# A change to a kernel

A Trainium2 kernel in Tile for eight cores. Each change is traced through the code before it is run; then its result is given, and at the end why.

## The inputs

From the reference program:

~~~python
D_MODEL = 1024
BATCH = 1
SEQ = 512
DEPTH = 1
HEAD_DIM = 64
A_HEADS = 8
A_WIDTH = A_HEADS * HEAD_DIM
DECAY_LORA = 64
ICLR_LORA = 64
GATE_LORA = 160
GN_EPS = 64e-5
B_HEADS = 8
B_WIDTH = B_HEADS * HEAD_DIM
MOBA_BLOCK = 256
MOBA_TOP_K = 3
MOBA_Q_CHUNK = 16
FFN_HIDDEN = ((8 * D_MODEL // 3 + 255) // 256) * 256
RMS_EPS = 1e-6
SHIFT_WIDTH = 3 * A_WIDTH + DECAY_LORA + ICLR_LORA + GATE_LORA
PROJ_WIDTH = SHIFT_WIDTH + 3 * B_WIDTH + 2 * D_MODEL
kernel_name = "hybrid_rwkv7_moba_gated_block"
_drawn_inputs = setup_float32
def setup_float32(seed: int = 0) -> dict:
    key = jax.random.key(0)
    ks = jax.random.split(key, 22)
    L = DEPTH
    f32 = jnp.float32
    def nrm(k, shape, scale):
        return jax.random.normal(k, shape, f32) * scale
    return {
        "x": nrm(ks[0], (BATCH, SEQ, D_MODEL), 1.0),
        "norm_mix_g": 1.0 + nrm(ks[1], (L, D_MODEL), 0.02),
        "w_in": nrm(ks[2], (L, D_MODEL, PROJ_WIDTH), D_MODEL ** -0.5),
        "mu_shift": jax.random.uniform(ks[3], (L, SHIFT_WIDTH), f32),
        "w0": jax.random.uniform(ks[4], (L, A_WIDTH), f32, -6.0, 0.0),
        "w_decay_up": nrm(ks[5], (L, DECAY_LORA, A_WIDTH), 0.5 * DECAY_LORA ** -0.5),
        "a0": nrm(ks[6], (L, A_WIDTH), 0.5),
        "w_iclr_up": nrm(ks[7], (L, ICLR_LORA, A_WIDTH), ICLR_LORA ** -0.5),
        "w_gate_up": nrm(ks[8], (L, GATE_LORA, A_WIDTH), GATE_LORA ** -0.5),
        "k_k": 0.85 + nrm(ks[9], (L, A_WIDTH), 0.05),
        "k_a": 1.0 + nrm(ks[10], (L, A_WIDTH), 0.05),
        "r_k": nrm(ks[11], (L, A_HEADS, HEAD_DIM), 0.1),
        "ln_x_w": 1.0 + nrm(ks[12], (L, A_WIDTH), 0.02),
        "ln_x_b": nrm(ks[13], (L, A_WIDTH), 0.02),
        "w_up_a": nrm(ks[14], (L, A_WIDTH, D_MODEL), A_WIDTH ** -0.5),
        "w_up_b": nrm(ks[15], (L, B_WIDTH, D_MODEL), B_WIDTH ** -0.5),
        "w_o": nrm(ks[16], (L, D_MODEL, D_MODEL), D_MODEL ** -0.5),
        "norm_ffn_g": 1.0 + nrm(ks[17], (L, D_MODEL), 0.02),
        "w_ffn_in": nrm(ks[18], (L, D_MODEL, 2 * FFN_HIDDEN), D_MODEL ** -0.5),
        "w_ffn_out": nrm(ks[19], (L, FFN_HIDDEN, D_MODEL), FFN_HIDDEN ** -0.5),
        "norm_final_g": 1.0 + nrm(ks[20], (D_MODEL,), 0.02),
    }
def setup_float32(seed=0):
    import zlib
    import numpy as np
    out = dict(_drawn_inputs(seed))
    spreads = {}
    factors = {'norm_mix_g': 3.801,
     'w_decay_up': 7.212,
     'k_k': 27.079,
     'k_a': 3.041,
     'ln_x_w': 61.998,
     'ln_x_b': 59.278,
     'norm_ffn_g': 11.659,
     'norm_final_g': 8.763}
    for name, (base, spread) in spreads.items():
        noise = np.random.default_rng([zlib.crc32(name.encode()), seed]).standard_normal(out[name].shape)
        drawn = base * np.exp(spread * noise) if base else spread * noise
        out[name] = __import__('jax').numpy.asarray(drawn.astype(out[name].dtype))
    for name, factor in factors.items():
        out[name] = (out[name] * factor).astype(out[name].dtype)
    return out
def setup_inputs():
    return {k: jnp.asarray(v).astype(jnp.bfloat16) for k, v in setup_float32(0).items()}
~~~

## The kernel

This version passes the check below. Parts that the changes do not touch are left out, as marked.

~~~python
import contextlib
import ml_dtypes
import numpy as np
import concourse.bass as bass
from concourse import mybir
BF = mybir.dt.bfloat16
F = mybir.dt.float32
ALU = mybir.AluOpType
ACT = mybir.ActivationFunctionType
KAPPA = 0.5 * float(np.exp(-0.5))
GROUPS = [list(range(8))]
def input_shard_spec():
    eight = ("core_a", "core_b", "hbm")
    spec = {"x": (None, eight, None), "w_ffn_out": (None, eight, None), "r_k": (None, eight, None)}
    for n in ("w0", "a0", "k_k", "k_a", "ln_x_w", "ln_x_b"):
        spec[n] = (None, eight)
    for n in ("w_decay_up", "w_iclr_up"):
        spec[n] = (None, None, eight)
    return spec
def _consts():
    p = np.arange(128)
    c = {}
    c["ident"] = np.eye(128)
    same = (p[:, None] // 64) == (p[None, :] // 64)
    s, t = p[:, None], p[None, :]
    l21 = same & (s % 64 < 32) & (t % 64 >= 32)
    tt, ss = p[:, None] % 32, np.arange(32)[None, :]
    lv = []
    for b in (1, 2, 4, 8, 16):
        lv.append((tt // (2 * b) == ss // (2 * b)) & (tt % (2 * b) >= b) & (ss % (2 * b) < b))
    lev1T = (tt // 2 == ss // 2) & (ss % 2 >= 1) & (tt % 2 < 1)
    c["lev01"] = np.concatenate([lv[0], lev1T], 1)
    c["lev"] = np.concatenate(lv[1:], 1)
    c["i32"] = tt == ss
    c["mMD"] = np.concatenate([same & (s < t), same & (s <= t)], 1)
    c["mLE"] = np.concatenate([l21, same & (s <= t)], 1)
    c["neg_qk"] = np.where(p[None, :] > p[:, None], -1e20, 0.0)
    c["neg_kq"] = np.where(p[:, None] > p[None, :], -1e20, 0.0)
    sm = np.zeros((128, 2, 32))
    for k in range(2):
        for q in range(128):
            sm[q, k, k * 16 + q % 16] = 1.0
    c["sumM"] = sm.reshape(128, 64)
    c["pair"] = (p[:, None] % 32 == p[None, :] % 32) & same
    cols, off = {}, 0
    for k, v in c.items():
        cols[k] = (off, v.shape[1])
        off += v.shape[1]
    arr = np.concatenate([np.asarray(v, np.float32) for v in c.values()], 1).astype(ml_dtypes.bfloat16)
    return arr, cols
def kernel(tc, ins, outs):
    nc = tc.nc
    out = outs[0]
    pid = nc.sync.partition_id()
    with contextlib.ExitStack() as st:
        sb = st.enter_context(tc.sbuf_pool(name="sb", bufs=1))
        pp = st.enter_context(tc.psum_pool(name="pp", bufs=1))
        cnt = [0]
        def S(shape, dt=BF, name=None, tag=None, bufs=1):
            cnt[0] += 1
            nm = f"{name or 's'}_{cnt[0]}"
            return sb.tile(shape, dt, name=nm, tag=tag or nm, bufs=bufs)
        BUFS = {"pj": 3, "ch": 4, "tp": 1}
        def PM(tag, shape=(128, 512), dt=F):
            cnt[0] += 1
            return pp.tile(list(shape), dt, name=f"{tag}_{cnt[0]}", tag=tag, bufs=BUFS[tag])
        sync, act, dve, pe, pool = nc.sync, nc.scalar, nc.vector, nc.tensor, nc.gpsimd
        mm = pe.matmul
        def load(dst, src, **kw):
            sync.dma_start(out=dst, in_=src, **kw)
        def colv(ap):
            return ap.rearrange("(p o) -> p o", o=1)
        xt = S([64, 1024], name="xt")
# ... lines 74 to 78 left out
        def C(k):
            o, n = ccol[k]
            return cst[:, o : o + n]
# ... lines 82 to 86 left out
        def cols(base, n=64):
            return w_in[:, :, bass.ds(pid * n + base, n)]
        wl = S([128, 8, 128], name="wl")
        load(wl[:], w_in[:, :, 1536:1664])
        wkr = S([128, 8, 128], name="wkr")
        load(wkr[:, :, 0:64], cols(512))
        load(wkr[:, :, 64:128], cols(0))
        prm = S([128, 12], name="prm")
        prf = S([128, 12], F, name="prf")
        pool.memset(prm[:], 0.0)
        mu = ins["mu_shift"][0]
# ... lines 98 to 103 left out
        load(wda[64:128], ins["w_iclr_up"][0])
        man = tc.manual_schedule(engines={mybir.EngineType.PE, mybir.EngineType.Activation, mybir.EngineType.DVE, mybir.EngineType.Pool})
        man.__enter__()
        dz = S([128, 512], name="dz")
        dve.memset(dz[:, 0:256], 0.0)
        pool.memset(dz[:, 256:512], 0.0)
        wm = PM("pj")
        def warm(n, cols_=512):
            for _ in range(n):
                mm(wm[:, 0:cols_], dz[:, 0:128], dz[:, 0:cols_], start=True, stop=True)
        warm(7)
        halfneg = S([128, 4], F, name="halfneg")
        pool.memset(halfneg[:], -0.5)
        identf = S([128, 128], F, name="identf")
        pool.tensor_copy(identf[:], ident)
        onec = S([128, 1], name="onec")
        pool.memset(onec[:], 1.0)
        junk = S([64, 2, 512], BF, name="junk")
        ss1 = S([64, 2], F, name="ss1")
        act.activation(junk[:, 0, :], xt[:, 0:512], ACT.Square, scale=1.0 / 32, accum_out=ss1[:, 0:1])
        dve.scalar_tensor_tensor(junk[:, 1, :], xt[:, 512:1024], 1.0 / 1024, xt[:, 512:1024], ALU.mult, ALU.mult, accum_out=ss1[:, 1:2])
        ptx = PM("tp", (128, 8, 64), BF)
        for k in range(8):
            pe.transpose(ptx[:, k, :], xt[:, 128 * k : 128 * k + 128], ident[0:64, 0:64])
        ms1 = S([64, 1], F, name="ms1")
        dve.scalar_tensor_tensor(ms1[:], ss1[:, 1:2], 1e-6, ss1[:, 0:1], ALU.add, ALU.add)
        rs1 = S([64, 1], F, name="rs1")
        pool.tensor_tensor(rs1[:], ms1[:], halfneg[0:64, 0:1], ALU.pow)
        xg = S([128, 8, 64], F, name="xg")
        dve.tensor_tensor(xg[:], ptx[:], g1[:].unsqueeze(2).to_broadcast([128, 8, 64]), ALU.mult)
        xoT = S([128, 8, 64], name="xoT")
        act.copy(xoT[:], ptx[:])
        pbc = PM("ch", (128, 64))
        mm(pbc[:], rs1[:].to_broadcast([64, 128]), identf[0:64, 0:64])
        hTo = S([128, 8, 64], name="hTo")
        dve.tensor_tensor(hTo[:], xg[:], pbc[:].unsqueeze(1).to_broadcast([128, 8, 64]), ALU.mult)
        warm(17)
        hT = S([128, 9, 512], name="hT", tag="hT")
        def exchange(dst, src, **pat):
            with tc.collective(replica_groups=GROUPS, shared_outs=[dst], sems=1) as cc:
                (recv,) = cc.sems
                inc = cc.remote_dma_broadcast_einops(dst, src, remote_sem=recv, **pat)
                cc.wait_inc(recv, inc, acquire=[dst])
        exchange(hT[:, 1:9], hTo[:].rearrange("p k t -> p (k t)"), repeat="R p f -> S p R f")
        hTv = hT[:, 1:9].rearrange("p r (k t) -> p k r t", t=64)
        scr = S([1, 8], name="scr")
        dve.memset(hT[:, 0, :], 0.0)
        load(scr[:], hTo[0:1, 0, 0:8])
        wvv = S([128, 8, 128], name="wvv")
        wqk = S([128, 8, 128], name="wqk")
        load(wvv[:, :, 0:64], cols(1024))
        load(wvv[:, :, 64:128], cols(2848))
        lo = ccol["neg_qk"][0]
        load(cst[:, 128:lo], cdram[:, 128:lo])
        load(wqk[:, :, 0:64], cols(1824))
        load(wqk[:, :, 64:128], cols(2336))
        load(cst[:, lo:], cdram[:, lo:])
        pos = np.arange(512)
        al = np.zeros((8, 2, 512), np.float32)
        for h in range(8):
            al[h, 0] = (pos % 256) * 2.0 ** -(h + 1)
            al[h, 1] = (pos // 256) * 256 * 2.0 ** -(h + 1)
        aldram = nc.inline_tensor(al.astype(ml_dtypes.bfloat16), name="alibi")
        KA = S([128, 512], name="KA")
        QA = S([128, 512], name="QA")
        pool.memset(KA[64:128, :], 0.0)
        pool.memset(KA[64:65, :], 1.0)
        pool.memset(QA[64:128, :], 0.0)
        pool.memset(QA[96:98, :], 1.0)
        load(KA[96:98, :], aldram[bass.ds(pid, 1)].rearrange("o r t -> (o r) t"))
        rkc = S([64, 1], name="rkc")
        load(rkc[:], colv(ins["r_k"][0].flatten()))
        lnw = S([128, 64], name="lnw")
        lnb = S([128, 64], name="lnb")
        load(lnw[:], ins["ln_x_w"][0].partition_broadcast(128))
        load(lnb[:], ins["ln_x_b"][0].partition_broadcast(128))
        wgd = S([128, 8, 160], name="wgd")
        load(wgd[:], w_in[:, :, 1664:1824])
        mugd = S([128, 2], name="mugd")
        pool.memset(mugd[:], 0.0)
        load(mugd[:, 0:1], colv(mu[1664:1792]))
        load(mugd[0:32, 1:2], colv(mu[1792:1824]))
        wgu = S([128, 512], name="wgu")
        wgu2 = S([32, 512], name="wgu2")
        load(wgu[:], ins["w_gate_up"][0][0:128])
        load(wgu2[:], ins["w_gate_up"][0][128:160])
# ... lines 190 to 192 left out
        hpv = S([128, 8], name="hpv")
        load(hpv[:], hT[:, bass.ds(pid, 1), :].rearrange("p o (k t) -> p (o k) t", t=64)[:, :, 63], allow_slow_non_contiguous=True)
        wup = S([128, 8, 1024], name="wup", tag="wup")
        for r in range(0, 8, 2):
# ... lines 197 to 204 left out
        for k in range(0, 8, 4):
            for j in range(2):
                load(wfi[:, k : k + 4, j, :], w_fi[:, k : k + 4, bass.ds(pid * 352 + 2816 * j, 352)])
        wfo = S([128, 3, 1024], name="wfo")
        load(wfo[:, 0:2, :], ins["w_ffn_out"][0][0:256].rearrange("(k p) c -> p k c", p=128))
        load(wfo[0:96, 2, :], ins["w_ffn_out"][0][256:352])
        gf = S([128, 512], name="gf")
        for p_ in range(2):
            for h in range(2):
                o = 64 * p_ + 32 * h
                load(gf[o : o + 32, :], ins["norm_final_g"][512 * h : 512 * h + 512].partition_broadcast(32))
        dve.tensor_copy(prf[:], prm[:])
        dve.tensor_copy(prf[64:128, 3:6], prf[0:64, 3:6])
        dve.tensor_copy(prf[64:128, 1:2], prf[0:64, 0:1])
        om = S([128, 12], F, name="om")
        dve.tensor_scalar(om[:], prf[:], -1.0, 1.0, ALU.mult, ALU.add)
        hb = S([128, 2], F, name="hb")
        dve.tensor_scalar(hb[:], prf[:, 3:5], 0.5, None, ALU.mult)
        c21 = S([128, 2], F, name="c21")
        dve.tensor_scalar(c21[0:64, 0:1], prf[0:64, 6:7], 0.5, None, ALU.mult)
        dve.tensor_scalar(c21[0:64, 1:2], prf[0:64, 6:7], -0.5, 1.0, ALU.mult, ALU.add)
        pool.memset(c21[64:128, :], -0.5)
        rmask = S([128, 512], BF, name="rmask")
        pool.memset(rmask[:], 1.0)
        pool.memset(rmask[:].rearrange("p (c t) -> p c t", t=64)[:, :, 0:1], 0.0)
        man.__exit__(None, None, None)
        def proj(ps, w, lohi=(0, 512)):
            r0, r1 = lohi[0] // 64, lohi[1] // 64
            for k in range(8):
                mm(ps[:].rearrange("p (r t) -> p r t", t=64), w[:, k, :], hTv[:, k, r0:r1], start=k == 0, stop=k == 7)
        HS = [(0, 0, 256), (1, 256, 512)]
        H_ = lambda shape, dt, nm: [S(shape, dt, name=nm) for _ in range(2)]
        def shift(o, pss_, j, n, sc_tag):
            t = S([128, 256], F, name="tsh", tag=sc_tag, bufs=2)
            act.activation(t[:], pss_[n][:], ACT.Copy, scale=om[:, j : j + 1])
            dve.scalar_tensor_tensor(o[n][:, 1:256], pss_[n][:, 0:255], prf[:, j : j + 1], t[:, 1:256], ALU.mult, ALU.add)
            if n == 0:
                pool.tensor_copy(o[0][:, 0:1], t[:, 0:1])
            else:
                dve.scalar_tensor_tensor(o[1][:, 0:1], pss_[0][:, 255:256], prf[:, j : j + 1], t[:, 0:1], ALU.mult, ALU.add)
        wa, kr, vv = H_([128, 256], BF, "wa"), H_([128, 256], BF, "kr"), H_([128, 256], BF, "vv")
        psw, psk = [], []
        for n, l, h in HS:
            psw.append(PM("pj", (128, 256)))
            proj(psw[n], wl, (l, h))
        for n, l, h in HS:
            psk.append(PM("pj", (128, 256)))
            proj(psk[n], wkr, (l, h))
        twd, thw, tha = H_([64, 256], BF, "twd"), H_([128, 256], F, "thw"), H_([128, 256], BF, "tha")
        cs, kkf, sq = H_([128, 256], F, "cs"), H_([128, 256], BF, "kkf"), H_([64, 256], BF, "sq")
        fac, kb, IP = H_([128, 256], BF, "fac"), H_([128, 256], BF, "kb"), H_([128, 256], BF, "IP")
        kn, KB, KBh = H_([128, 256], BF, "kn"), H_([128, 256], BF, "KB"), H_([128, 256], BF, "KBh")
        ssb, inv = H_([128, 2], F, "ssb"), H_([128, 2], F, "inv")
        AR = H_([128, 2, 2, 128], BF, "AR")
        Pt = H_([128, 4, 65], BF, "Pt")
        DG = H_([64, 4, 64], BF, "DG")
        for n in range(2):
            pool.memset(Pt[n][:, :, 0:1], 1.0)
        pwa = []
        for n, l, h in HS:
            shift(wa, psw, 8, n, "sht")
            act.activation(twd[n][:], wa[n][0:64, :], ACT.Tanh)
            pwa.append([PM("ch", (128, 256)) for _ in range(2)])
            for j, (lw, rh) in enumerate(((wda[0:64], twd[n][:]), (wda[64:128], wa[n][64:128, :]))):
                for o in (0, 64):
                    mm(pwa[n][j][o : o + 64, :], lw, rh, start=True, stop=True, skip_group_check=True)
            shift(kr, psk, 1, n, "sht2")
            act.activation(thw[n][:], pwa[n][0][:], ACT.Tanh, scale=0.5, bias=hb[:, 0:1])
            dve.tensor_scalar(kkf[n][0:64], kr[n][0:64], prf[0:64, 5:6], None, ALU.mult)
            dve.tensor_tensor(sq[n][:], kkf[n][0:64], kkf[n][0:64], ALU.mult)
            pss = PM("ch", (128, 2))
            for i in range(2):
                mm(pss[:, i : i + 1], sq[n][:, 128 * i : 128 * i + 128], onec[0:64, :], start=i == 0, stop=True, skip_group_check=True)
            dve.tensor_scalar(ssb[n][:], pss[:], 1e-24, None, ALU.max)
            pool.tensor_tensor(inv[n][:], ssb[n][:], halfneg[:, 0:2], ALU.pow)
            dve.tensor_scalar(thw[n][:], thw[n][:], 1.0, None, ALU.add)
            dve.tensor_tensor_scan(cs[n][:], rmask[:, 0:256], thw[n][:], 0.0, ALU.mult, ALU.add)
            act.activation(tha[n][:], pwa[n][1][:], ACT.Tanh, scale=0.5, bias=hb[:, 1:2])
            act.activation(kkf[n][64:128], kr[n][0:64], ACT.Copy, scale=prf[0:64, 5:6])
            pool.tensor_scalar(fac[n][:], tha[n][:], c21[:, 0:1], c21[:, 1:2], ALU.mult, ALU.add)
            act.activation(Pt[n][:, :, 1:65], cs[n][:].rearrange("p (c t) -> p c t", t=64), ACT.Exp, scale=-KAPPA)
            act.activation(IP[n][:], cs[n][:], ACT.Exp, scale=KAPPA)
            pbk = PM("ch", (128, 256))
            for i in range(2):
                mm(pbk[:, 128 * i : 128 * i + 128], inv[n][:, i : i + 1].to_broadcast([128, 128]), identf[:], start=i == 0, stop=True, skip_group_check=True)
            dve.tensor_tensor(kn[n][:], pbk[:], kkf[n][:], ALU.mult)
            c4 = lambda ap: ap.rearrange("p (c t) -> p c t", t=64)
            i4v = lambda ap: ap.rearrange("p (i c t) -> p i c t", i=2, c=2)
            AR5 = AR[n][:].rearrange("p i a (c t) -> p i a c t", c=2)
            P4 = Pt[n][:].rearrange("p (i c) t -> p i c t", c=2)
            dve.tensor_tensor(AR5[:, :, 0], i4v(kn[n][:]), P4[:, :, :, 0:64], ALU.mult)
            dve.tensor_tensor(kb[n][64:128], kn[n][64:128], fac[n][64:128], ALU.mult)
            dve.tensor_tensor(KB[n][64:128], kb[n][64:128], IP[n][64:128], ALU.mult)
        c4 = lambda ap: ap.rearrange("p (c t) -> p c t", t=64)
        i4v = lambda ap: ap.rearrange("p (i c t) -> p i c t", i=2, c=2)
        L01, Lb, XX = [None] * 2, [None] * 2, [None] * 2
        MD, LE = H_([128, 2, 2, 128], BF, "MD"), H_([128, 2, 2, 128], BF, "LE")
        G, KBt, Vt = H_([128, 2, 128], BF, "G"), H_([128, 2, 128], BF, "KBt"), H_([128, 2, 64], BF, "Vt")
        VB = H_([128, 2, 65], BF, "VB")
        for n in range(2):
            pool.memset(VB[n][:, :, 64:65], 1.0)
        lev = C("lev").rearrange("p (b s) -> p b s", b=4)
        mk = lambda k: C(k).unsqueeze(1).to_broadcast([128, 2, 256])
        def lmat(n):
            pL = PM("ch", (128, 2, 2, 32))
            for a in range(2):
                for i in range(2):
                    for q in range(4):
                        ts = slice(32 * q, 32 * q + 32)
                        tok = slice(128 * i + 32 * q, 128 * i + 32 * q + 32)
                        x_, y_ = AR[n][64:128, i, 0, ts], KB[n][64:128, tok]
                        mm(pL[ts, a, i, :], x_ if a == 0 else y_, y_ if a == 0 else x_, start=(i == 0 and a == 0), stop=True, skip_group_check=True)
            L01[n] = S([128, 2, 2, 32], name="L01")
            dve.tensor_tensor(L01[n][:], pL[:], C("lev01").rearrange("p (a s) -> p a s", a=2).unsqueeze(2).to_broadcast([128, 2, 2, 32]), ALU.mult)
            XX[n] = S([128, 2, 2, 32], name="XX")
            dve.tensor_tensor(XX[n][:].rearrange("p a i s -> p (a i) s"), L01[n][:].rearrange("p a i s -> p (a i) s"), C("i32").unsqueeze(1).to_broadcast([128, 4, 32]), ALU.add)
            Lb[n] = S([128, 4, 2, 32], name="Lb")
            dve.tensor_tensor(Lb[n][:], pL[:, 0].unsqueeze(1).to_broadcast([128, 4, 2, 32]), lev.unsqueeze(2).to_broadcast([128, 4, 2, 32]), ALU.mult)
        def level(n, b):
            pW = PM("ch", (128, 2, 32))
            for i in range(2):
                for q in range(4):
                    ts = slice(32 * q, 32 * q + 32)
                    mm(pW[ts, i, :], Lb[n][ts, b, i, :], XX[n][ts, 1, i, :], start=i == 0, stop=True, tile_position=(32 * q, 32 * q), skip_group_check=True)
            WT = S([128, 2, 32], name="WT")
            act.copy(WT[:], pW[:])
            pX = PM("ch", (128, 2, 2, 32))
            for i in range(2):
                for q in range(4):
                    ts = slice(32 * q, 32 * q + 32)
                    mm(pX[ts, 0, i, :], WT[ts, i, :], XX[n][ts, 0, i, :], start=i == 0, stop=True, tile_position=(32 * q, 32 * q), skip_group_check=True)
                    mm(pX[ts, 1, i, :], XX[n][ts, 0, i, :], WT[ts, i, :], start=False, stop=True, tile_position=(32 * q, 32 * q), skip_group_check=True)
            XN = S([128, 2, 2, 32], name="XN")
            dve.tensor_tensor(XN[:], pX[:], XX[n][:], ALU.add)
            XX[n] = XN
        def mats(n, hp):
            p_ = PM("ch", (128, 2, 256))
            for i in range(2):
                mm(p_[:, i, :], KB[n][hp : hp + 64, 128 * i : 128 * i + 128], AR[n][hp : hp + 64, i].rearrange("p a t -> p (a t)"), start=i == 0, stop=True, skip_group_check=True)
            dst, m = (MD, "mMD") if hp == 0 else (LE, "mLE")
            dve.tensor_tensor(dst[n][:].rearrange("p i a t -> p i (a t)"), p_[:], mk(m), ALU.mult)
        def aT_(n):
            p_ = PM("tp", (128, 2, 64), BF)
            for i in range(2):
                pe.transpose(p_[:, i, :], AR[n][0:64, i, 0, :], ident[0:64, 0:64])
            act.copy(G[n][:, :, 0:64], p_[:])
        def kbT_(n):
            p_ = PM("tp", (128, 2, 128), BF)
            for i in range(2):
                pe.transpose(p_[:, i, :], KBh[n][:, 128 * i : 128 * i + 128], ident)
            act.copy(KBt[n][:], p_[:])
        def vT_(n):
            p_ = PM("tp", (128, 2, 128), BF)
            for i in range(2):
                pe.transpose(p_[:, i, :], vv[n][:, 128 * i : 128 * i + 128], ident)
            act.copy(Vt[n][:], p_[:, :, 0:64])
            act.copy(VB[n][:, :, 0:64], p_[:, :, 64:128])
        def mv_(n):
            p_ = PM("ch", (128, 2, 64))
            for i in range(2):
                mm(p_[:, i, :], MD[n][:, i, 0, :], Vt[n][:, i, :], start=i == 0, stop=True, skip_group_check=True)
            act.copy(G[n][:, :, 64:128], p_[:])
        def scaled(n):
            AR5 = AR[n][:].rearrange("p i a (c t) -> p i a c t", c=2)
            P4 = Pt[n][:].rearrange("p (i c) t -> p i c t", c=2)
            pool.tensor_tensor(kb[n][0:64], kr[n][0:64], fac[n][0:64], ALU.mult)
            dve.tensor_tensor(KB[n][0:64], kb[n][0:64], IP[n][0:64], ALU.mult)
            for hp in (0, 64):
                dve.tensor_tensor(AR5[hp : hp + 64, :, 1], i4v(kr[n][64:128, :]), P4[64:128, :, :, 1:65], ALU.mult)
            pool.tensor_tensor(c4(KBh[n][:]), c4(KB[n][:]), Pt[n][:, :, 64:65].to_broadcast([128, 4, 64]), ALU.mult)
            pool.tensor_tensor(DG[n][:], ident[0:64, 0:64].unsqueeze(1).to_broadcast([64, 4, 64]), Pt[n][0:64, :, 64:65].to_broadcast([64, 4, 64]), ALU.mult)
        psv = []
        for n in range(2):
            lmat(n)
        for n, l, h in HS:
            psv.append(PM("pj", (128, 256)))
            proj(psv[n], wvv, (l, h))
        for n in range(2):
            level(n, 0)
        for n in range(2):
            scaled(n)
            mats(n, 0)
        for n in range(2):
            level(n, 1)
        for n in range(2):
            shift(vv, psv, 2, n, "sht")
            vT_(n)
            aT_(n)
        for n in range(2):
            level(n, 2)
        for n in range(2):
            mv_(n)
# ... lines 397 to 400 left out
        def applyX(n, rhs):
            pz = PM("ch", (128, 2, 128))
            for i in range(2):
                for q in range(4):
                    ts = slice(32 * q, 32 * q + 32)
                    mm(pz[ts, i, :], XX[n][ts, 1, i, :], rhs[ts, i, :], start=i == 0, stop=True, tile_position=(32 * q, 32 * q), skip_group_check=True)
            return pz
        Z0, G2, Z = H_([128, 2, 128], BF, "Z0"), H_([128, 2, 128], BF, "G2"), H_([128, 2, 128], BF, "Z")
        FT, H, GT = H_([64, 2, 2, 64], BF, "FT"), H_([64, 2, 2, 64], F, "H"), H_([64, 2, 128], BF, "GT")
        pY = [None] * 2
        def solve(n):
            pz = applyX(n, G[n])
            act.copy(Z0[n][:], pz[:])
            pg = PM("ch", (128, 2, 128))
            for i in range(2):
                mm(pg[:, i, :], LE[n][:, i, 0, :], Z0[n][:, i, :], start=i == 0, stop=True, skip_group_check=True)
            dve.tensor_tensor(G2[n][:], pg[:], G[n][:], ALU.add)
            pz = applyX(n, G2[n])
            act.copy(Z[n][:], pz[:])
# ... lines 420 to 440 left out
        add = S([128, 4, 64], name="add")
        def step(c):
            n, i, h = c // 4, (c // 2) % 2, c % 2
            pS = PM("ch", (64, 64))
            mm(pS[:], FT[n][:, i, h, :], Sb[:, c, :])
            dve.tensor_tensor(Sb[:, c + 1, :], pS[:], H[n][:, i, h, :], ALU.add)
        def ybase(n):
            pGT = PM("ch", (64, 2, 128))
            for i in range(2):
                mm(pGT[:, i, :], Z[n][:, i, 0:64], LE[n][:, i, 1, :], start=i == 0, stop=True, skip_group_check=True)
            dve.tensor_tensor(GT[n][:], pGT[:], AR[n][0:64, :, 1, :], ALU.add)
            pY[n] = PM("ch", (128, 2, 64))
            for i in range(2):
                mm(pY[n][:, i, :], LE[n][:, i, 1, :], Z[n][:, i, 64:128], start=i == 0, stop=False, skip_group_check=True)
                mm(pY[n][:, i, :], MD[n][:, i, 1, :], Vt[n][:, i, :], start=False, stop=False, skip_group_check=True)
        def ychunk(c):
            n, i, h = c // 4, (c // 2) % 2, c % 2
            rs = slice(64 * h, 64 * h + 64)
            mm(pY[n][rs, i, :], GT[n][:, i, rs], Sb[:, c, :], start=False, stop=True, skip_group_check=True)
        def stats(i):
            py = pY[i // 2][:, i % 2, :]
            dve.bn_stats(st6[:, i, :], py)
            dve.bn_aggr(mv[:, i, :], st6[:, i, :])
            dve.tensor_scalar(ve[:, i : i + 1], mv[:, i, 1:2], 64e-5, None, ALU.add)
            pool.tensor_tensor(rsd[:, i : i + 1], ve[:, i : i + 1], halfneg[:, 0:1], ALU.pow)
            dve.scalar_tensor_tensor(yc[:, i, :], py, mv[:, i, 0:1], lnw[:], ALU.subtract, ALU.mult)
        def yout(i):
            dve.scalar_tensor_tensor(yab[:, i, 0:64], yc[:, i, :], rsd[:, i : i + 1], add[:, i, :], ALU.mult, ALU.add)
        def ytr(i):
            pty = PM("tp", (128, 128), BF)
            pe.transpose(pty[:], yab[:, i, :], ident)
            act.copy(yT[:, 128 * i : 128 * i + 128], pty[:])
# ... lines 473 to 475 left out
        def bonus(n):
            pool.tensor_copy(rk[n][:], kr[n][64:128, :])
            pool.tensor_tensor(rk[n][:], rk[n][:], kb[n][0:64], ALU.mult)
            pbn = PM("ch", (128, 2))
            for i in range(2):
                mm(pbn[:, i : i + 1], rk[n][:, 128 * i : 128 * i + 128], rkc[:], start=i == 0, stop=True, skip_group_check=True)
            act.copy(bon[:, 2 * n : 2 * n + 2], pbn[:])
            nn = slice(2 * n, 2 * n + 2)
            pool.tensor_tensor(tmpb[:, nn], Vt[n][:], bon[:, nn].unsqueeze(2).to_broadcast([128, 2, 64]), ALU.mult)
            pool.tensor_tensor(add[:, nn], tmpb[:, nn], lnb[:].unsqueeze(1).to_broadcast([128, 2, 64]), ALU.add)
# ... lines 486 to 509 left out
        stats(2)
        ychunk(6)
        ychunk(7)
        stats(3)
        yout(2)
        yout(3)
        psq = PM("pj")
        proj(psq, wqk)
        act.activation(QA[0:64, :], psq[0:64, :], ACT.Copy, scale=0.125)
        act.copy(KA[0:64, :], psq[64:128, :])
        mx = S([128, 4], F, name="mx")
        mxb = S([128, 4], name="mxb")
        QB = S([128, 512], name="QB")
        for i in range(4):
            n = 128 * (i + 1)
            pq = PM("pj", (128, n))
            mm(pq[:], QA[0:98, 128 * i : n], KA[0:98, 0:n], start=True, stop=False)
            mm(pq[:, 128 * i : n], ident, C("neg_qk"), start=False, stop=True)
            dve.tensor_reduce(mx[:, i : i + 1], pq[:], mybir.AxisListType.X, ALU.max)
        pool.tensor_scalar(mxb[:], mx[:], -1.0, None, ALU.mult)
        pool.tensor_copy(QB[:], QA[:])
        pmr = PM("pj")
        for i in range(4):
            mm(pmr[64:65, 128 * i : 128 * i + 128], mxb[:, i : i + 1], ident, start=i == 0, stop=True, skip_group_check=True)
        act.copy(QB[64:65, :], pmr[64:65, :])
        pex = []
        po_ = None
        for j in range(4):
            n = 512 - 128 * j
            pk = PM("pj", (128, n))
            mm(pk[:], KA[0:98, 128 * j : 128 * j + 128], QB[0:98, 128 * j : 512], start=True, stop=False)
            mm(pk[:, 0:128], ident, C("neg_kq"), start=False, stop=True)
            pex.append(S([128, n], name="pexp"))
            act.activation(pex[j][:], pk[:], ACT.Exp)
        po_ = PM("pj", (128, 4, 65))
# ... lines 545 to 633 left out
        TG = ("pj", "ch", "pj", "ch", "pj", "ch")
        aT = []
        for m in range(3):
            n = sizes[m]
            pgu = []
            for j in range(2):
                p_ = PM(TG[2 * m + j], (n, 512))
                for k in range(8):
                    mm(p_[:].rearrange("p (r t) -> p r t", t=64), wfi[:, k, j, 128 * m : 128 * m + n], hFv[:, k], start=k == 0, stop=k == 7)
                pgu.append(p_)
            th = S([n, 512], name="th", tag="th", bufs=2)
            act.activation(th[:], pgu[0][:], ACT.Tanh, scale=0.5)
            t1 = S([n, 512], F, name="t1", tag="t1", bufs=2)
            dve.scalar_tensor_tensor(t1[:], th[:], 1.0, pgu[0][:], ALU.add, ALU.mult)
            a_ = S([n, 4, 8, 16], name="aT")
            v3 = lambda ap: ap.rearrange("p (s t a) -> p s t a", s=8, t=4)
            dve.tensor_tensor(a_[:].rearrange("p t s a -> p s t a"), v3(t1[:]), v3(pgu[1][:]), ALU.mult)
            aT.append(a_)
        x1 = S([128, 512], F, name="x1")
        pxr = PM("tp")
        for dt in range(8):
            for p_ in range(2):
                o = 64 * p_ + 32 * (dt // 4)
                mm(pxr[o : o + 32, 128 * (dt % 4) : 128 * (dt % 4) + 128], x1T[:, dt, 32 * p_ : 32 * p_ + 32], identf[:], start=dt % 4 == 0, stop=True, tile_position=(0, o), skip_group_check=True)
        act.copy(x1[:], pxr[:])
        sumM = C("sumM").rearrange("p (t m) -> p t m", t=2)
        pairf = S([128, 128], F, name="pairf")
        pool.tensor_copy(pairf[:], C("pair"))
        par = [S([128, 2, 1024], name="par") for _ in range(2)]
        rc = [S([128, 2, 1024], name="rc") for _ in range(2)]
        x2 = S([128, 512], F, name="x2")
        jk = S([128, 512], name="jk")
        ssq = S([128, 1], F, name="ssq")
        msq = S([128, 1], F, name="msq")
# ... lines 668 to 671 left out
        def ffn_out(p_):
            e = 0
            for tt in range(2):
                t = 2 * p_ + tt
                for h in range(2):
                    po_ = PM(TG[(2 * t + h) % 6])
                    for m in range(3):
                        n = sizes[m]
                        mm(po_[:], aT[m][:, t].rearrange("p s a -> p (s a)"), wfo[0:n, m, 512 * h : 512 * h + 512], start=m == 0, stop=m == 2)
                    dst = par[p_][:, tt, 512 * h : 512 * h + 512]
                    if e % 2 == 0:
                        act.activation(dst, po_[:], ACT.Copy, scale=0.5)
                    else:
                        dve.tensor_scalar(dst, po_[:], 0.5, None, ALU.mult)
                    e += 1
        def final(p_):
# ... lines 688 to 710 left out
~~~

## The check

Each version is built for the chip and then run in the instruction-level simulator with its race detector on. The run must end, and the outputs must be finite and agree with the reference within bounds. A version can fail by a data race, a semaphore race, a deadlock, NaN or inf, wrong values, a read of memory that it has not written, or a refusal by the build. The simulator fills memory that was never written with NaN and refuses most reads of bytes that still belong to an earlier tile. Tile gives a tile its slot at its first write; tiles of one tag take their slots in the order in which the code first writes them, while other ready work may be reordered; a deadlock over slots is found when the kernel is built.

## Change 1, to the kernel above

~~~diff
--- before.py
+++ after.py
@@ -41,7 +41,6 @@
         for q in range(128):
             sm[q, k, k * 16 + q % 16] = 1.0
     c["sumM"] = sm.reshape(128, 64)
-    c["pair"] = (p[:, None] % 32 == p[None, :] % 32) & same
     cols, off = {}, 0
     for k, v in c.items():
         cols[k] = (off, v.shape[1])
@@ -114,6 +113,26 @@
         warm(7)
         halfneg = S([128, 4], F, name="halfneg")
         pool.memset(halfneg[:], -0.5)
+        KA = S([128, 512], name="KA")
+        QA = S([128, 512], name="QA")
+        mugd = S([128, 2], name="mugd")
+        c21 = S([128, 2], F, name="c21")
+        rmask = S([128, 256], BF, name="rmask")
+        dve.memset(rmask[:], 1.0)
+        dve.memset(rmask[:].rearrange("p (c t) -> p c t", t=64)[:, :, 0:1], 0.0)
+        pool.memset(KA[64:128, :], 0.0)
+        pool.memset(KA[64:65, :], 1.0)
+        pool.memset(QA[64:128, :], 0.0)
+        pool.memset(QA[96:98, :], 1.0)
+        pool.memset(mugd[:], 0.0)
+        pool.memset(c21[64:128, :], -0.5)
+        Pt = [S([128, 4, 65], BF, name="Pt") for _ in range(2)]
+        VB = [S([128, 2, 65], BF, name="VB") for _ in range(2)]
+        for n in range(2):
+            pool.memset(Pt[n][:, :, 0:1], 1.0)
+            pool.memset(VB[n][:, :, 64:65], 1.0)
+        hT = S([128, 9, 512], name="hT", tag="hT")
+        dve.memset(hT[:, 0, :], 0.0)
         identf = S([128, 128], F, name="identf")
         pool.tensor_copy(identf[:], ident)
         onec = S([128, 1], name="onec")
@@ -137,8 +156,7 @@
         mm(pbc[:], rs1[:].to_broadcast([64, 128]), identf[0:64, 0:64])
         hTo = S([128, 8, 64], name="hTo")
         dve.tensor_tensor(hTo[:], xg[:], pbc[:].unsqueeze(1).to_broadcast([128, 8, 64]), ALU.mult)
-        warm(17)
-        hT = S([128, 9, 512], name="hT", tag="hT")
+        warm(11)
         def exchange(dst, src, **pat):
             with tc.collective(replica_groups=GROUPS, shared_outs=[dst], sems=1) as cc:
                 (recv,) = cc.sems
@@ -147,7 +165,10 @@
         exchange(hT[:, 1:9], hTo[:].rearrange("p k t -> p (k t)"), repeat="R p f -> S p R f")
         hTv = hT[:, 1:9].rearrange("p r (k t) -> p k r t", t=64)
         scr = S([1, 8], name="scr")
-        dve.memset(hT[:, 0, :], 0.0)
+        pairf = S([128, 128], F, name="pairf")
+        pa_ = np.arange(128)
+        pairnp = ((pa_[:, None] % 32 == pa_[None, :] % 32) & (pa_[:, None] // 64 == pa_[None, :] // 64)).astype(np.float32)
+        pdram = nc.inline_tensor(pairnp, name="pairs")
         load(scr[:], hTo[0:1, 0, 0:8])
         wvv = S([128, 8, 128], name="wvv")
         wqk = S([128, 8, 128], name="wqk")
@@ -164,12 +185,6 @@
             al[h, 0] = (pos % 256) * 2.0 ** -(h + 1)
             al[h, 1] = (pos // 256) * 256 * 2.0 ** -(h + 1)
         aldram = nc.inline_tensor(al.astype(ml_dtypes.bfloat16), name="alibi")
-        KA = S([128, 512], name="KA")
-        QA = S([128, 512], name="QA")
-        pool.memset(KA[64:128, :], 0.0)
-        pool.memset(KA[64:65, :], 1.0)
-        pool.memset(QA[64:128, :], 0.0)
-        pool.memset(QA[96:98, :], 1.0)
         load(KA[96:98, :], aldram[bass.ds(pid, 1)].rearrange("o r t -> (o r) t"))
         rkc = S([64, 1], name="rkc")
         load(rkc[:], colv(ins["r_k"][0].flatten()))
@@ -179,8 +194,6 @@
         load(lnb[:], ins["ln_x_b"][0].partition_broadcast(128))
         wgd = S([128, 8, 160], name="wgd")
         load(wgd[:], w_in[:, :, 1664:1824])
-        mugd = S([128, 2], name="mugd")
-        pool.memset(mugd[:], 0.0)
         load(mugd[:, 0:1], colv(mu[1664:1792]))
         load(mugd[0:32, 1:2], colv(mu[1792:1824]))
         wgu = S([128, 512], name="wgu")
@@ -208,6 +221,7 @@
         wfo = S([128, 3, 1024], name="wfo")
         load(wfo[:, 0:2, :], ins["w_ffn_out"][0][0:256].rearrange("(k p) c -> p k c", p=128))
         load(wfo[0:96, 2, :], ins["w_ffn_out"][0][256:352])
+        load(pairf[:], pdram[:, :])
         gf = S([128, 512], name="gf")
         for p_ in range(2):
             for h in range(2):
@@ -220,89 +234,145 @@
         dve.tensor_scalar(om[:], prf[:], -1.0, 1.0, ALU.mult, ALU.add)
         hb = S([128, 2], F, name="hb")
         dve.tensor_scalar(hb[:], prf[:, 3:5], 0.5, None, ALU.mult)
-        c21 = S([128, 2], F, name="c21")
         dve.tensor_scalar(c21[0:64, 0:1], prf[0:64, 6:7], 0.5, None, ALU.mult)
         dve.tensor_scalar(c21[0:64, 1:2], prf[0:64, 6:7], -0.5, 1.0, ALU.mult, ALU.add)
-        pool.memset(c21[64:128, :], -0.5)
-        rmask = S([128, 512], BF, name="rmask")
-        pool.memset(rmask[:], 1.0)
-        pool.memset(rmask[:].rearrange("p (c t) -> p c t", t=64)[:, :, 0:1], 0.0)
-        man.__exit__(None, None, None)
         def proj(ps, w, lohi=(0, 512)):
             r0, r1 = lohi[0] // 64, lohi[1] // 64
             for k in range(8):
                 mm(ps[:].rearrange("p (r t) -> p r t", t=64), w[:, k, :], hTv[:, k, r0:r1], start=k == 0, stop=k == 7)
         HS = [(0, 0, 256), (1, 256, 512)]
         H_ = lambda shape, dt, nm: [S(shape, dt, name=nm) for _ in range(2)]
-        def shift(o, pss_, j, n, sc_tag):
-            t = S([128, 256], F, name="tsh", tag=sc_tag, bufs=2)
-            act.activation(t[:], pss_[n][:], ACT.Copy, scale=om[:, j : j + 1])
-            dve.scalar_tensor_tensor(o[n][:, 1:256], pss_[n][:, 0:255], prf[:, j : j + 1], t[:, 1:256], ALU.mult, ALU.add)
-            if n == 0:
-                pool.tensor_copy(o[0][:, 0:1], t[:, 0:1])
-            else:
-                dve.scalar_tensor_tensor(o[1][:, 0:1], pss_[0][:, 255:256], prf[:, j : j + 1], t[:, 0:1], ALU.mult, ALU.add)
         wa, kr, vv = H_([128, 256], BF, "wa"), H_([128, 256], BF, "kr"), H_([128, 256], BF, "vv")
-        psw, psk = [], []
-        for n, l, h in HS:
-            psw.append(PM("pj", (128, 256)))
-            proj(psw[n], wl, (l, h))
-        for n, l, h in HS:
-            psk.append(PM("pj", (128, 256)))
-            proj(psk[n], wkr, (l, h))
         twd, thw, tha = H_([64, 256], BF, "twd"), H_([128, 256], F, "thw"), H_([128, 256], BF, "tha")
         cs, kkf, sq = H_([128, 256], F, "cs"), H_([128, 256], BF, "kkf"), H_([64, 256], BF, "sq")
         fac, kb, IP = H_([128, 256], BF, "fac"), H_([128, 256], BF, "kb"), H_([128, 256], BF, "IP")
         kn, KB, KBh = H_([128, 256], BF, "kn"), H_([128, 256], BF, "KB"), H_([128, 256], BF, "KBh")
         ssb, inv = H_([128, 2], F, "ssb"), H_([128, 2], F, "inv")
         AR = H_([128, 2, 2, 128], BF, "AR")
-        Pt = H_([128, 4, 65], BF, "Pt")
         DG = H_([64, 4, 64], BF, "DG")
-        for n in range(2):
-            pool.memset(Pt[n][:, :, 0:1], 1.0)
-        pwa = []
-        for n, l, h in HS:
-            shift(wa, psw, 8, n, "sht")
+        tsw, tsk, tsv = H_([128, 256], F, "tsw"), H_([128, 256], F, "tsk"), H_([128, 256], F, "tsv")
+        psw, psk, psv, pwa, pss, pbk = ([None] * 2 for _ in range(6))
+        c4 = lambda ap: ap.rearrange("p (c t) -> p c t", t=64)
+        i4v = lambda ap: ap.rearrange("p (i c t) -> p i c t", i=2, c=2)
+        P4 = lambda n: Pt[n][:].rearrange("p (i c) t -> p i c t", c=2)
+        AR5 = lambda n: AR[n][:].rearrange("p i a (c t) -> p i a c t", c=2)
+        def half(n):
+            return (256 * n, 256 * n + 256)
+        def projw(n):
+            psw[n] = PM("pj", (128, 256))
+            proj(psw[n], wl, half(n))
+        def projk(n):
+            psk[n] = PM("pj", (128, 256))
+            proj(psk[n], wkr, half(n))
+        def t_(dst, ps, j, n):
+            act.activation(dst[n][:], ps[n][:], ACT.Copy, scale=om[:, j : j + 1])
+        def sh_(o, t, ps, j, n):
+            dve.scalar_tensor_tensor(o[n][:, 1:256], ps[n][:, 0:255], prf[:, j : j + 1], t[n][:, 1:256], ALU.mult, ALU.add)
+            if n == 0:
+                dve.tensor_copy(o[0][:, 0:1], t[0][:, 0:1])
+            else:
+                dve.scalar_tensor_tensor(o[1][:, 0:1], ps[0][:, 255:256], prf[:, j : j + 1], t[1][:, 0:1], ALU.mult, ALU.add)
+        def twd_(n):
             act.activation(twd[n][:], wa[n][0:64, :], ACT.Tanh)
-            pwa.append([PM("ch", (128, 256)) for _ in range(2)])
+        def pwa_(n):
+            pwa[n] = [PM("ch", (128, 256)) for _ in range(2)]
             for j, (lw, rh) in enumerate(((wda[0:64], twd[n][:]), (wda[64:128], wa[n][64:128, :]))):
                 for o in (0, 64):
                     mm(pwa[n][j][o : o + 64, :], lw, rh, start=True, stop=True, skip_group_check=True)
-            shift(kr, psk, 1, n, "sht2")
-            act.activation(thw[n][:], pwa[n][0][:], ACT.Tanh, scale=0.5, bias=hb[:, 0:1])
+        def th_(dst, n, j):
+            act.activation(dst[n][:], pwa[n][j][:], ACT.Tanh, scale=0.5, bias=hb[:, j : j + 1])
+        def kkl(n):
             dve.tensor_scalar(kkf[n][0:64], kr[n][0:64], prf[0:64, 5:6], None, ALU.mult)
             dve.tensor_tensor(sq[n][:], kkf[n][0:64], kkf[n][0:64], ALU.mult)
-            pss = PM("ch", (128, 2))
-            for i in range(2):
-                mm(pss[:, i : i + 1], sq[n][:, 128 * i : 128 * i + 128], onec[0:64, :], start=i == 0, stop=True, skip_group_check=True)
-            dve.tensor_scalar(ssb[n][:], pss[:], 1e-24, None, ALU.max)
+        def kku(n):
+            act.activation(kkf[n][64:128], kr[n][0:64], ACT.Copy, scale=prf[0:64, 5:6])
+        def ssq_(n):
+            pss[n] = PM("ch", (128, 2))
+            for i in range(2):
+                mm(pss[n][:, i : i + 1], sq[n][:, 128 * i : 128 * i + 128], onec[0:64, :], start=i == 0, stop=True, skip_group_check=True)
+        def ssb_(n):
+            dve.tensor_scalar(ssb[n][:], pss[n][:], 1e-24, None, ALU.max)
             pool.tensor_tensor(inv[n][:], ssb[n][:], halfneg[:, 0:2], ALU.pow)
+        def plus1(n):
             dve.tensor_scalar(thw[n][:], thw[n][:], 1.0, None, ALU.add)
-            dve.tensor_tensor_scan(cs[n][:], rmask[:, 0:256], thw[n][:], 0.0, ALU.mult, ALU.add)
-            act.activation(tha[n][:], pwa[n][1][:], ACT.Tanh, scale=0.5, bias=hb[:, 1:2])
-            act.activation(kkf[n][64:128], kr[n][0:64], ACT.Copy, scale=prf[0:64, 5:6])
+        def scan_(n):
+            dve.tensor_tensor_scan(cs[n][:], rmask[:], thw[n][:], 0.0, ALU.mult, ALU.add)
+        def fac_(n):
             pool.tensor_scalar(fac[n][:], tha[n][:], c21[:, 0:1], c21[:, 1:2], ALU.mult, ALU.add)
-            act.activation(Pt[n][:, :, 1:65], cs[n][:].rearrange("p (c t) -> p c t", t=64), ACT.Exp, scale=-KAPPA)
+        def exps(n):
+            act.activation(Pt[n][:, :, 1:65], c4(cs[n][:]), ACT.Exp, scale=-KAPPA)
             act.activation(IP[n][:], cs[n][:], ACT.Exp, scale=KAPPA)
-            pbk = PM("ch", (128, 256))
-            for i in range(2):
-                mm(pbk[:, 128 * i : 128 * i + 128], inv[n][:, i : i + 1].to_broadcast([128, 128]), identf[:], start=i == 0, stop=True, skip_group_check=True)
-            dve.tensor_tensor(kn[n][:], pbk[:], kkf[n][:], ALU.mult)
-            c4 = lambda ap: ap.rearrange("p (c t) -> p c t", t=64)
-            i4v = lambda ap: ap.rearrange("p (i c t) -> p i c t", i=2, c=2)
-            AR5 = AR[n][:].rearrange("p i a (c t) -> p i a c t", c=2)
-            P4 = Pt[n][:].rearrange("p (i c) t -> p i c t", c=2)
-            dve.tensor_tensor(AR5[:, :, 0], i4v(kn[n][:]), P4[:, :, :, 0:64], ALU.mult)
+        def bc_(n):
+            pbk[n] = PM("ch", (128, 256))
+            for i in range(2):
+                mm(pbk[n][:, 128 * i : 128 * i + 128], inv[n][:, i : i + 1].to_broadcast([128, 128]), identf[:], start=i == 0, stop=True, skip_group_check=True)
+        def knAB(n):
+            dve.tensor_tensor(kn[n][:], pbk[n][:], kkf[n][:], ALU.mult)
+            dve.tensor_tensor(AR5(n)[:, :, 0], i4v(kn[n][:]), P4(n)[:, :, :, 0:64], ALU.mult)
             dve.tensor_tensor(kb[n][64:128], kn[n][64:128], fac[n][64:128], ALU.mult)
             dve.tensor_tensor(KB[n][64:128], kb[n][64:128], IP[n][64:128], ALU.mult)
-        c4 = lambda ap: ap.rearrange("p (c t) -> p c t", t=64)
-        i4v = lambda ap: ap.rearrange("p (i c t) -> p i c t", i=2, c=2)
+        def projv(n, ks):
+            if ks[0] == 0:
+                psv[n] = PM("pj", (128, 256))
+            for k in ks:
+                mm(psv[n][:].rearrange("p (r t) -> p r t", t=64), wvv[:, k, :], hTv[:, k, 4 * n : 4 * n + 4], start=k == 0, stop=k == 7)
+        psq = []
+        def projq(ks):
+            if ks[0] == 0:
+                psq.append(PM("pj"))
+            for k in ks:
+                mm(psq[0][:].rearrange("p (r t) -> p r t", t=64), wqk[:, k, :], hTv[:, k], start=k == 0, stop=k == 7)
+        R = lambda a_, b_: list(range(a_, b_))
+        projw(0)
+        t_(tsw, psw, 8, 0)
+        sh_(wa, tsw, psw, 8, 0)
+        projw(1)
+        t_(tsw, psw, 8, 1)
+        twd_(0)
+        sh_(wa, tsw, psw, 8, 1)
+        projk(0)
+        pwa_(0)
+        t_(tsk, psk, 1, 0)
+        sh_(kr, tsk, psk, 1, 0)
+        th_(thw, 0, 0)
+        projk(1)
+        twd_(1)
+        pwa_(1)
+        th_(tha, 0, 1)
+        kkl(0)
+        plus1(0)
+        t_(tsk, psk, 1, 1)
+        th_(thw, 1, 0)
+        projv(0, R(0, 3))
+        ssq_(0)
+        scan_(0)
+        ssb_(0)
+        fac_(0)
+        kku(0)
+        sh_(kr, tsk, psk, 1, 1)
+        projv(0, R(3, 8))
+        projv(1, R(0, 4))
+        plus1(1)
+        kkl(1)
+        exps(0)
+        ssq_(1)
+        projv(1, R(4, 8))
+        bc_(0)
+        scan_(1)
+        ssb_(1)
+        th_(tha, 1, 1)
+        fac_(1)
+        kku(1)
+        exps(1)
+        projq(R(0, 4))
+        knAB(0)
+        bc_(1)
+        knAB(1)
+        man.__exit__(None, None, None)
+        projq(R(4, 8))
         L01, Lb, XX = [None] * 2, [None] * 2, [None] * 2
         MD, LE = H_([128, 2, 2, 128], BF, "MD"), H_([128, 2, 2, 128], BF, "LE")
         G, KBt, Vt = H_([128, 2, 128], BF, "G"), H_([128, 2, 128], BF, "KBt"), H_([128, 2, 64], BF, "Vt")
-        VB = H_([128, 2, 65], BF, "VB")
-        for n in range(2):
-            pool.memset(VB[n][:, :, 64:65], 1.0)
         lev = C("lev").rearrange("p (b s) -> p b s", b=4)
         mk = lambda k: C(k).unsqueeze(1).to_broadcast([128, 2, 256])
         def lmat(n):
@@ -365,20 +435,14 @@
                 mm(p_[:, i, :], MD[n][:, i, 0, :], Vt[n][:, i, :], start=i == 0, stop=True, skip_group_check=True)
             act.copy(G[n][:, :, 64:128], p_[:])
         def scaled(n):
-            AR5 = AR[n][:].rearrange("p i a (c t) -> p i a c t", c=2)
-            P4 = Pt[n][:].rearrange("p (i c) t -> p i c t", c=2)
             pool.tensor_tensor(kb[n][0:64], kr[n][0:64], fac[n][0:64], ALU.mult)
             dve.tensor_tensor(KB[n][0:64], kb[n][0:64], IP[n][0:64], ALU.mult)
             for hp in (0, 64):
-                dve.tensor_tensor(AR5[hp : hp + 64, :, 1], i4v(kr[n][64:128, :]), P4[64:128, :, :, 1:65], ALU.mult)
+                dve.tensor_tensor(AR5(n)[hp : hp + 64, :, 1], i4v(kr[n][64:128, :]), P4(n)[64:128, :, :, 1:65], ALU.mult)
             pool.tensor_tensor(c4(KBh[n][:]), c4(KB[n][:]), Pt[n][:, :, 64:65].to_broadcast([128, 4, 64]), ALU.mult)
             pool.tensor_tensor(DG[n][:], ident[0:64, 0:64].unsqueeze(1).to_broadcast([64, 4, 64]), Pt[n][0:64, :, 64:65].to_broadcast([64, 4, 64]), ALU.mult)
-        psv = []
         for n in range(2):
             lmat(n)
-        for n, l, h in HS:
-            psv.append(PM("pj", (128, 256)))
-            proj(psv[n], wvv, (l, h))
         for n in range(2):
             level(n, 0)
         for n in range(2):
@@ -387,7 +451,8 @@
         for n in range(2):
             level(n, 1)
         for n in range(2):
-            shift(vv, psv, 2, n, "sht")
+            t_(tsv, psv, 2, n)
+            sh_(vv, tsv, psv, 2, n)
             vT_(n)
             aT_(n)
         for n in range(2):
@@ -513,8 +578,7 @@
         stats(3)
         yout(2)
         yout(3)
-        psq = PM("pj")
-        proj(psq, wqk)
+        psq = psq[0]
         act.activation(QA[0:64, :], psq[0:64, :], ACT.Copy, scale=0.125)
         act.copy(KA[0:64, :], psq[64:128, :])
         mx = S([128, 4], F, name="mx")
@@ -657,8 +721,6 @@
                 mm(pxr[o : o + 32, 128 * (dt % 4) : 128 * (dt % 4) + 128], x1T[:, dt, 32 * p_ : 32 * p_ + 32], identf[:], start=dt % 4 == 0, stop=True, tile_position=(0, o), skip_group_check=True)
         act.copy(x1[:], pxr[:])
         sumM = C("sumM").rearrange("p (t m) -> p t m", t=2)
-        pairf = S([128, 128], F, name="pairf")
-        pool.tensor_copy(pairf[:], C("pair"))
         par = [S([128, 2, 1024], name="par") for _ in range(2)]
         rc = [S([128, 2, 1024], name="rc") for _ in range(2)]
         x2 = S([128, 512], F, name="x2")
~~~

### Trace

1. Hunks in order.
 - `c["pair"]` leaves the constant table.
 - KA, QA, mugd, c21, rmask (now 256 wide), Pt, VB and hT are created early with their memsets; `warm(17)` becomes `warm(11)`.
 - `pairf` becomes an fp32 DMA load from `pdram`.
 - Late copies of those tiles and memsets go.
 - The projection and key preparation is split into helpers and placed inside the manual region, with psv and half of psq added.
 - `tsw/tsk/tsv` replace the rotating `tsh` tiles.
 - `scaled` calls `P4(n)`, `AR5(n)`; `psq = psq[0]`; the late `pairf` copy goes.

2. Constants. Does removing the last column block shift another block? `pair` was appended last, so every other offset stays, and `load(cst[:, lo:], cdram[:, lo:])` still ends at the table end. Values: the new `pairnp` is the same boolean (`%32` equal and same 64-half), in fp32. `pairf` and `pdram` are both fp32, so no cast rides on the sync DMA, which the Trainium skill on DMA allows only from GpSimd. The printed reader of `C("pair")` is gone with the hunk. Closed on the printed lines.

3. Early memsets. Does a memset now follow a write it should precede? KA: `[64:128]=0`, `[64:65]=1`, then the load of rows 96:98; rows 0:64 come later from psq. QA: 64:128 zero, then 96:98 one; rows 0:64 later. mugd: zero, then its two loads. c21: rows 64:128 here, rows 0:64 by the two `dve.tensor_scalar` lines before `fac_`. Pt column 0 is set here and columns 1:65 by `exps`; VB column 64 here, 0:64 by `vT_`. Each byte keeps a writer before its first printed reader, under the same tile.

4. rmask. The scan reads `rmask[:]`, 128x256, against cs and thw of 256. Zeros sit at columns 0, 64, 128, 192, as the former slice `[:, 0:256]` held. Shapes agree.

5. hT. The first write is now `dve.memset(hT[:, 0, :], 0.0)`, before the exchange. Can it clobber received data? The exchange writes `hT[:, 1:9]`; the memset touches index 0 only. The reader `hT[:, bass.ds(pid, 1), :]` can select index 0 on core 0 and comes after both writers, so its dependencies cover both. Every core runs the same allocation, so the remote address has the same origin. No overlap remains.

6. Slots of `pj`, three banks. First writes run: wm, psw0, psw1, psk0, psk1, psv0, psv1, psq.
 - psk0 takes wm's bank after `warm(11)`.
 - psk1 needs psw0 or psw1 released. psw0's readers are `t_(tsw, psw, 8, 0)`, `sh_` for 0 and, through `ps[0][:, 255:256]`, `sh_` for 1. All stand before `projk(1)`.
 - psv0 needs the other of the two; psw1 is last read by `sh_(wa, tsw, psw, 8, 1)`, earlier.
 - psv1 needs psk0 or psk1 released; psk0 is last read by `sh_(kr, tsk, psk, 1, 1)`, which stands before `projv(1, R(0, 4))`.
 - psq needs the other of the two; psk1 is last read by that same `sh_`.
 Each release depends only on instructions earlier in the written order, so fixed queues cannot form a cycle here.

7. Slots of `ch`, four banks: pbc, pwa00, pwa01, pwa10, then pwa11 on pbc's bank, freed by the hTo product. Before pss0, pwa00 is freed by `th_(thw, 0, 0)`; before pss1, pwa01 by `th_(tha, 0, 1)`; before pbk0, pwa10 by `th_(thw, 1, 0)`; before pbk1, pwa11 by `th_(tha, 1, 1)`. Each of the four releases precedes its allocation, so a bank is free for each. No deadlock in the manual region.

8. Order of operands in the manual list, half 0: `sh_` wa, `twd_`, `pwa_`, `th_` thw, `plus1`, `scan_`, `exps`; and `sh_` kr, `kkl`, `ssq_`, `ssb_`, `bc_`; then `fac_`, `kku`, `knAB`. Half 1: `th_(thw, 1, 0)` before `plus1(1)`, before `scan_(1)`, before `exps(1)`; `sh_(kr, 1)` before `kkl(1)`, `ssq_(1)`, `ssb_(1)`, `bc_(1)`; `th_(tha, 1, 1)` before `fac_(1)`, before `knAB(1)`. No reader precedes its writer. The sync loads of wvv and wqk read only input data.

9. Split accumulation. Does another matmul spoil an open group? psv0 runs k=0..2, then `ssq_(0)`, then k=3..7; psq runs k=0..3, `bc_(1)`, then 4..7. The Trainium skill on PSUM says `first_mm` clears bits only over its own 2 KiB bank and written quadrants. pss and pbk tiles live in other banks, so the sums of psv and psq survive. `start` is true only at k==0 and `stop` only at k==7 across the split. `projv` uses `hTv[:, k, 4n:4n+4]`, the same token ranges as 0:256 and 256:512.

10. psq held long. It occupies one `pj` bank from `projq(R(0, 4))` to the QA and KA copies after `yout(3)`. Can later `pj` tiles starve? psv0 and psv1 are released by the vv shift. Those two copies need only psq and memsets already done, and stand after `man.__exit__`, so they may be issued early even if a later tile needs that bank. Lines 397-400, 420-440, 473-475 and 486-509 may allocate `pj`; they are left out and not guessed at. On the printed lines no cycle appears.

11. Legality and names. New engine work is SBUF or PSUM reads by ACT and DVE; Pool touches only SBUF (`inv`, `fac`). Inputs of `knAB` pairs start in the same partition half. `dve.tensor_copy(o[0][:, 0:1], t[0][:, 0:1])` is an fp32 to bf16 SBUF copy. `psq = psq[0]` rebinds after the last `projq` call. The tsh change is six 1 KiB tiles against four slots, about 2 KiB more, less 512 B of rmask and 256 B of constants: small growth.

12. Weighing. The riskiest new access is psq's early bank in `pj`, closed by the releases of psk0 and psk1 in `sh_(kr, tsk, psk, 1, 1)` and by copies that are free to run early. No printed line yields a race, a stale read or a changed value. The forecast is a pass, with residual doubt on left-out `pj` users.

Verdict before the run: it passes the check (chance of passing: 79 in 100).

### Result

The version passed the check.

## Why change 1 passed

A near version read memory that it had not written, or went out of bounds:

~~~text
concourse.bass_interp.WorkerFailure: Worker process crashed during simulation: 1 (exit code 1), 2 (exit code 1), 3 (exit code 1), 4 (exit code 1), 5 (exit code 1), 6 (exit code 1), 7 (exit code 1), 8 (exit code 1)
Worker 1 raised RuntimeError: Attempt to read data for sbuf tensor tha_64_289 (id: 66) accessed memory that's uninitialized
(The other workers' errors are in this exception's `raised`, and on stderr.)
~~~

From that version to this one:

~~~diff
--- before.py
+++ after.py
@@ -361,6 +361,6 @@
         scan_(1)
         ssb_(1)
+        th_(tha, 1, 1)
         fac_(1)
-        th_(tha, 1, 1)
         kku(1)
         exps(1)
~~~

The order of the written calls is what could most easily have broken. The change cuts each half's key preparation into helpers and interleaves them by hand inside the manual region, so every reader must be written after the call that fills its operand.

For half 1, `fac_` runs `pool.tensor_scalar(fac[n][:], tha[n][:], ...)`. The only writer of that `tha` tile is `th_(dst, n, j)`, an `act.activation` from `pwa[n][j]`. This version writes `th_(tha, 1, 1)` directly before `fac_(1)`, so the dependency drawn from the tile's access history makes the Pool read wait for the Activation write.

The near version has the two calls swapped. The read is then traced when the tile has no writer, so nothing can order it after one, and the later activation is only a write after a read. The run said so: "sbuf tensor tha_64_289 (id: 66) accessed memory that's uninitialized". The name `tha` and the single moved line tie the message to `fac_(1)`; that the tile is half 1's follows from the diff, since half 0 keeps `th_(tha, 0, 1)` before `fac_(0)`.

The rule comes from the message, together with Tile tracking dependencies by access history. The simulator's pass does not settle the chip run, which is not run.

The trace in hindsight. Step 8 decided it: "`th_(tha, 1, 1)` before `fac_(1)`, before `knAB(1)`" is exactly the pair that the near version swaps. No step's conclusion is found false. Step 8's "then `fac_`, `kku`, `knAB`" is not the written order, since `fac_(0)` and `kku(0)` stand before `bc_(0)`; neither reads what `bc_` writes, so no reader precedes its writer there. The bank counts of steps 6 and 7 recount correctly: three `pj` banks for eight tiles, and four `ch` banks.

Step 12 ranked the early psq bank as the riskiest access, while the near version broke at the call order instead. Step 8 gave half 0 without naming `th_(tha, 0, 1)`, which does stand before `fac_(0)`. Step 10 left unseen `pj` users open; the pass settles that doubt for the build and the simulator.

To carry over. When a loop body is split into helpers that are interleaved by hand, check for every helper and every half that the call which writes an operand is written before the call which reads it, as with `th_(tha, n, 1)` and `fac_(n)`.
